# A change to a kernel

A Trainium2 kernel in Tile for eight cores. Each change is traced through the code before it is run; then its result is given, and at the end why.

## The inputs

From the reference program:

~~~python
D_MODEL = 1024
BATCH = 1
SEQ = 2048
DEPTH = 2
GRID_W = 64
CTX_LEN = 256
EPS = 1e-6
POOL_GROUPS = 4
POOL_WINDOWS = (2, 4, 8, 16)
POOL_WIDTH = D_MODEL // 4
POOL_GROUP_DIM = POOL_WIDTH // POOL_GROUPS
HEAD_DIM = 128
N_Q_HEADS = (D_MODEL - POOL_WIDTH) // HEAD_DIM
N_KV_HEADS = 2
ATT_WIDTH = N_Q_HEADS * HEAD_DIM
KV_WIDTH = N_KV_HEADS * HEAD_DIM
Q_BLOCK = 128
ROPE_THETA = 10000.0
ROPE_FREQS = HEAD_DIM // 4
EVEN_SPLITS = (POOL_WIDTH, 2 * POOL_WIDTH, 2 * POOL_WIDTH + ATT_WIDTH,
               2 * POOL_WIDTH + ATT_WIDTH + KV_WIDTH, 2 * POOL_WIDTH + ATT_WIDTH + 2 * KV_WIDTH)
EVEN_IN = 2 * POOL_WIDTH + 2 * ATT_WIDTH + 2 * KV_WIDTH
EVEN_MIX = POOL_WIDTH + ATT_WIDTH
HY_ORDER = 2
HY_WIDTH = 3 * D_MODEL // 4
HY_EMB = 33
HY_BANDS = (HY_EMB - 1) // 2
HY_HIDDEN = 64
HY_DECAY_TARGET = 1e-2
HY_FAST_DECAY = 0.3
HY_SLOW_DECAY = 1.5
FN_WIDTH = D_MODEL - HY_WIDTH
ODD_IN = (HY_ORDER + 2) * HY_WIDTH + 2 * FN_WIDTH
ODD_MIX = HY_WIDTH + FN_WIDTH
~~~

## The kernel

This version passes the check below. Parts that the changes do not touch are left out, as marked.

~~~python
import math
import numpy as np
import ml_dtypes
import concourse.bass as bass
import concourse.tile as tile
from concourse import mybir
BF = mybir.dt.bfloat16
FH = mybir.dt.float16
F32 = mybir.dt.float32
ALU = mybir.AluOpType
ACTF = mybir.ActivationFunctionType
AX = mybir.AxisListType
RG = [list(range(8))]
# ... lines 14 to 73 left out
def _fft_consts():
# ... lines 75 to 111 left out
    for r in range(16):
        f1 = r if r <= 8 else r - 8
        ph = 2 * np.pi * a16 * f1 / 16
# ... lines 115 to 119 left out
    for f1 in range(16):
        th = 2 * np.pi * ((b[:, None] * (f1 + 16 * f2[None, :])) % 2048) / 2048
# ... lines 122 to 126 left out
def _filter_consts():
    L = 2048
    t = np.linspace(0.0, 1.0, L, dtype=np.float32).astype(np.float64)[:, None]
    w = (2.0 * math.pi * np.arange(L) / L)[:, None]
    f = np.linspace(1e-4, 15, 16, dtype=np.float32).astype(np.float64)[None, :]
    emb = np.concatenate([t, np.cos(f * w), -np.sin(f * w)], -1)
    rev = (L - np.arange(L)) % L
    e2 = np.concatenate([emb.T, emb[rev].T], 0)
# ... lines 135 to 137 left out
    mx, mn = math.log(1e-2) / 0.3, math.log(1e-2) / 1.5
# ... lines 139 to 148 left out
def _fn_cs():
    k = np.arange(256)
    th = 2 * np.pi * (np.outer(k, k) % 256) / 256
    n = 1.0 / math.sqrt(2048.0 * 256.0)
    return np.stack([np.cos(th) * n, np.sin(th) * n], 1).reshape(256, 512)
def kernel(tc, ins, outs):
# ... lines 155 to 158 left out
    pid = nc.partition_id()
# ... lines 160 to 171 left out
    d_emb = inl("c_emb", embc)
    d_dec = inl("c_dec", dec)
    d_fcs = inl("c_fcs", _fn_cs())
    x, ctx = ins["x"], ins["ctx"]
# ... lines 176 to 178 left out
    with ExitStack() as st:
# ... lines 180 to 182 left out
        wk = st.enter_context(tc.sbuf_pool(name="work", bufs=2))
        dp = st.enter_context(tc.tile_pool(name="dram", bufs=1, space=bass.MemoryType.DRAM))
        pp = st.enter_context(tc.psum_pool(name="psum", bufs=1))
        def ps(shape, dt=F32, tag="s", name="ps"):
            bufs = {"s": 5, "t": 2, "o": 1}[tag]
            return pp.tile(shape, dt, tag=tag, name=name, bufs=bufs)
        def T(shape, dt=BF, name="t", tag=None, pool=None, **kw):
            return (pool or cp).tile(shape, dt, name=name, tag=tag or name, **kw)
        def RING(shape, name, dt=BF):
            return cp.tile(shape, dt, name=name, tag="ring", bufs=4)
        def BIG(shape, name, dt=BF):
            return cp.tile(shape, dt, name=name, tag="big6", bufs=4)
# ... lines 195 to 200 left out
        def dump(name, ap):
            if dbg is not None and name in dbg:
                shape = list(ap.shape)
                d = nc.dram_tensor("dbg_" + name, shape, ap.dtype)
                nc.sync.dma_start(out=d[tuple(slice(None) for _ in shape)], in_=ap)
        man = ExitStack()
        man.enter_context(tc.manual_schedule(engines={mybir.EngineType.PE, mybir.EngineType.Activation, mybir.EngineType.DVE, mybir.EngineType.Pool, mybir.EngineType.SP}))
        sync = nc.sync
        cc_raw = T([128, 2, 8], name="cc_raw")
        bm = T([1, 2, 384], name="bm")
        nc.scalar.dma_start(out=cc_raw[:, 0, :], in_=ins["c"][0, :].rearrange("(p k) -> p k", k=8))
        nc.scalar.dma_start(out=cc_raw[:, 1, :], in_=ins["c_ctx"][:].rearrange("(p k) -> p k", k=8))
# ... lines 213 to 218 stand in the diff
        sync.dma_start(out=cxt[:], in_=ctx[0, :, :])
        sm = T([128, 832], name="sm")
        sync.dma_start(out=sm[:], in_=d_sm[:, :])
        rows = T([95, 128], name="rows")
        sync.dma_start(out=rows[0:16, :], in_=ins["norm_g"][:, :].rearrange("l (k p) -> (l k) p", p=128))
        sync.dma_start(out=rows[90:91, :], in_=ins["q_norm_g"][:, :])
        sync.dma_start(out=rows[91:92, :], in_=ins["k_norm_g"][:, :])
# ... lines 226 to 249 stand in the diff
        def rpow(out_ap, ss_ap, inv_n, post=1.0):
            p, n = ss_ap.shape
            tmp = wk.tile([128, 16], F32, name="rpt")
            nc.vector.tensor_scalar(tmp[:p, :n], ss_ap, inv_n, 1e-6, op0=ALU.mult, op1=ALU.add)
            if post == 1.0:
# ... lines 255 to 260 left out
        nc.scalar.activation(cth[:], cc_raw[:], ACTF.Tanh, scale=0.5)
        cth2 = wk.tile([128, 2, 8], F32, name="cth2")
        nc.vector.tensor_scalar(cth2[:], cth[:], 0.5, 0.5, op0=ALU.mult, op1=ALU.add)
        cc = T([128, 8, 2], name="cc")
        nc.vector.tensor_tensor(cc[:].rearrange("p k s -> p s k"), cth2[:], cc_raw[:], op=ALU.mult)
        modp = T([128, 2, 2, 8, 2], F32, name="modp")
        gateb = T([128, 2, 1024], FH, name="gateb")
# ... lines 268 to 274 stand in the diff
            nc.vector.tensor_copy(m_loc[:], pm[:])
            return m_loc
        def modulate_x(l, m_loc):
            m_all = T([2, 8, 384], FH, name="m_all%d" % l, tag=("bigB", "hkT")[l])
            m_alls[l] = m_all
            with tc.collective(replica_groups=RG, shared_outs=[m_all[:]], sems=1) as c_:
                inc = c_.remote_dma_broadcast_einops(m_all[:], m_loc[:], remote_sem=c_.sems[0], repeat="R p f -> S p R f")
                c_.wait_inc(c_.sems[0], inc, acquire=[m_all[:]])
        def mrow(l, t):
# ... lines 284 to 290 stand in the diff
            sc1 = wk.tile([128, 8, 2], F32, name="sc1")
            nc.vector.tensor_scalar(sc1[:], pm[:, 8:16, :], 1.0, None, op0=ALU.add)
            nc.vector.tensor_tensor(modp[:, l, 1, :, :], sc1[:], prm[:, l * 8:(l + 1) * 8].unsqueeze(2).to_broadcast([128, 8, 2]), op=ALU.mult)
        def gates(l):
            for hh in range(2):
                pm = ps([128, 512], tag="t")
                for t in range(4):
# ... lines 298 to 305 stand in the diff
        nc.scalar.activation(sq_junk[0:32, :], cxt[:], ACTF.Square, accum_out=ss[0:32, 2:3])
        rs = T([128, 4], F32, name="rs")
        rpow(rs[:, 0:3], ss[:, 0:3], 1.0 / 1024)
        modulate_x(0, m_loc0)
        nc.gpsimd.memset(Wkv[0:1, 0, 256:257], 0.0)
        sync.dma_start(out=Wkv[:, :, 256:512], in_=w0v[:, :, 1536:1792])
# ... lines 312 to 319 stand in the diff
        nc.vector.tensor_copy(IDH[:], ID)
        IDF = T([128, 128], F32, name="IDF")
        nc.vector.tensor_copy(IDF[:], ID)
        prm = T([128, 95], F32, name="prm")
        pp_ = ps([128, 95], BF, tag="o")
        nc.tensor.transpose(pp_[:], rows[:], ID[0:95, 0:95])
        nc.vector.tensor_copy(prm[:], pp_[:])
        xn = T([128, 2, 1024], FH, name="xn", tag="yT")
        for q in range(2):
# ... lines 329 to 334 stand in the diff
            pt = ps([128, 2, 288], FH)
            pts.append(pt)
            for kk in range(2):
                k = k2 * 2 + kk
                for q in range(2):
                    nc.tensor.transpose(pt[:, kk, q * 128:(q + 1) * 128], xn[:, q, k * 128:(k + 1) * 128], IDH[:])
                nc.tensor.transpose(pt[:, kk, 256:288], cxn[:, k * 128:(k + 1) * 128], IDH[0:32, 0:32])
        modparams(0)
        for k2 in range(4):
            for kk in range(2):
                k = k2 * 2 + kk
                for (c0, c1, s_) in ((0, 256, 0), (256, 288, 1)):
                    if kk == 0:
                        nc.scalar.activation(hT[:, k, c0:c1], pts[k2][:, kk, c0:c1], ACTF.Identity, bias=modp[:, 0, 0, k, s_:s_ + 1], scale=modp[:, 0, 1, k, s_:s_ + 1])
                    else:
                        nc.vector.tensor_scalar(hT[:, k, c0:c1], pts[k2][:, kk, c0:c1], modp[:, 0, 1, k, s_:s_ + 1], modp[:, 0, 0, k, s_:s_ + 1], op0=ALU.mult, op1=ALU.add)
        dump("hT", hT[:])
        qg = prm[:, 90:92]
        Ct = T([128, 2, 288], F32, name="Ct", tag="Ct")
        rotg = T([128, 2, 128], FH, name="rotg")
# ... lines 355 to 357 left out
        KV = T([128, 1088], FH, name="KV", tag="KV")
# ... lines 359 to 363 left out
        for h in range(2):
# ... lines 365 to 368 left out
            kb = wk.tile([128, 288], FH, name="qb", tag="qb")
            nc.scalar.copy(kb[:], pk[:])
            sq = wk.tile([128, 288], BF, name="qsq", tag="qsq")
            nc.scalar.activation(sq[:], pk[:], ACTF.Square)
            kbs.append(kb)
            sqs.append(sq)
        def vproj(t, c0, n, out_ap, eng):
            m = 128 if t < 2 else 32
            pv = ps([128, 256], tag="t")
            for k in range(8):
                nc.tensor.matmul(pv[0:m, :], hT[:, k, t * 128:t * 128 + m], Wkv[:, k, c0:c0 + 256], start=(k == 0), stop=(k == 7))
# ... lines 380 to 384 left out
        for h in range(2):
            pr = ps([128, 288])
            nc.tensor.matmul(pr[:], rotg[:, 1, :], kbs[h][:], start=True, stop=True)
            for t in range(3):
                n = 128 if t < 2 else 32
                nc.tensor.matmul(kss[0:n, h * 3 + t:h * 3 + t + 1], sqs[h][:, t * 128:t * 128 + n], ones_b[:, 0:1], start=True, stop=True)
# ... lines 391 to 394 left out
            nc.gpsimd.tensor_tensor(kk_t[:, h, :], t1[:], t2[:], op=ALU.add)
# ... lines 396 to 400 left out
        cv = T([32, 256], FH, name="cv")
        vproj(2, 256, 256, cv[:], 0)
        ed_in = dp.tile([48, 256], FH, name="ed_in")
        ed_out = dp.tile([8, 48, 256], FH, name="ed_out")
        sync.dma_start(out=ed_in[0:32, :], in_=cv[:])
        av = T([128, 2, 256], FH, name="av")
# ... lines 407 to 418 left out
        KVa = T([128, 8, 1088], FH, name="KVa", tag="bigB")
        gates(0)
        edv = ed_out[:, :, :].rearrange("r a b -> (r a b)")
        with tc.collective(replica_groups=RG, shared_outs=[KVa[:], edv], sems=2) as c_:
            i1 = c_.remote_dma_broadcast_einops(KVa[:], KV[:], remote_sem=c_.sems[0], repeat="R p f -> S p R f")
            i2 = c_.remote_dma_broadcast_einops(edv, ed_in[:, :].rearrange("a b -> (a b)"), remote_sem=c_.sems[1], repeat="R c -> S (R c)")
            c_.wait_inc(c_.sems[0], i1, acquire=[KVa[:]])
            c_.wait_inc(c_.sems[1], i2, acquire=[edv])
        nc.gpsimd.memset(wm[0:1, 1, 0, 0:1], 0.0)
        sync.dma_start(out=wm[:, 1, :, :], in_=ins["w_mod"][1, :, :].rearrange("(p k) n -> p k n", k=8))
        qT = T([128, 6, 256], FH, name="qT", tag="qT")
        qss = ps([128, 16], tag="o")
        pend = None
        def q_rest(h, pk, kb, sq):
            pr = ps([128, 256])
            nc.tensor.matmul(pr[:], rotg[:, 0, :], kb[:, 0:256], start=True, stop=True)
            for t in range(2):
                nc.tensor.matmul(qss[:, h * 2 + t:h * 2 + t + 1], sq[:, t * 128:(t + 1) * 128], ones_b[:, 0:1], start=True, stop=True)
# ... lines 437 to 440 left out
            nc.vector.tensor_tensor(qT[:, h, :], t1[:, 0:256], t2[:, 0:256], op=ALU.add)
        for h in range(6):
# ... lines 443 to 445 left out
            kb = wk.tile([128, 288], FH, name="qb", tag="qb")
            nc.scalar.copy(kb[:, 0:256], pk[:])
            sq = wk.tile([128, 288], BF, name="qsq", tag="qsq")
            nc.scalar.activation(sq[:, 0:256], pk[:], ACTF.Square)
# ... lines 450 to 461 left out
        CV = T([128, 2, 256], FH, name="CV")
        for t in range(2):
            sync.dma_start(out=CV[:, t, :], in_=ed_out[t * 4:(t + 1) * 4, 0:32, :])
        halo = T([128, 256], FH, name="halo")
        sync.dma_start(out=halo[:], in_=ed_out[:, 32:48, :])
        pw = T([128, 2, 128], name="pw")
        nc.gpsimd.memset(pw[:], 0.0)
# ... lines 469 to 483 stand in the diff
        sync.dma_start(out=mskt[:], in_=d_msk[bass.ds(pid, 1), :, :].rearrange("o p f -> (o p) f"))
        def silu2(out_ap, in_ps, n, tag):
            th = wk.tile([128, 512], F32, name="sth", tag="sth")
            nc.scalar.activation(th[:, 0:n], in_ps, ACTF.Tanh, scale=0.5)
            nc.vector.scalar_tensor_tensor(out_ap, th[:, 0:n], 1.0, in_ps, op0=ALU.add, op1=ALU.mult)
# ... lines 489 to 498 left out
        yT = T([128, 8, 256], FH, name="yT", tag="yT")
        psc = T([128, 2], F32, name="psc")
        nc.vector.tensor_scalar(psc[:], prm[:, 88:90], 0.5, None, op0=ALU.mult)
        def u_bg(t, c0, c1):
            pv = ps([128, 512], tag="t")
            for k in range(8):
                nc.tensor.matmul(pv[:, 0:c1 - c0], hT[:, k, t * 128:(t + 1) * 128], Wb[:, k, c0:c1], start=(k == 0), stop=(k == 7))
            silu2(bg[:, t, c0:c1], pv[:, 0:c1 - c0], c1 - c0, "bg")
        def u_ag(g):
            pv = ps([128, 256], tag="t")
            for k in range(8):
                nc.tensor.matmul(pv[:], wap[:, k * 256 + g * 128:k * 256 + (g + 1) * 128], hT[:, k, 0:256], start=(k == 0), stop=(k == 7))
            silu2(ag[:, g, :], pv[:], 256, "ag")
        def u_pool(cg):
            pd = ps([128, 256], tag="t")
            for gi in range(2):
                g = cg * 2 + gi
                for t in range(3):
                    lh = av[:, t, g * 64:(g + 1) * 64] if t < 2 else halo[:, g * 64:(g + 1) * 64]
                    nc.tensor.matmul(pd[gi * 64:(gi + 1) * 64, :], lh, plb[:, g, t, :], start=(t == 0), stop=(t == 2))
            dT = wk.tile([128, 256], FH, name="dT", tag="qb")
            nc.scalar.copy(dT[:], pd[:])
# ... lines 521 to 570 stand in the diff
        sync.dma_start(out=wap[:, 2048:5120], in_=d_pool[bass.ds(pid, 1), :, :].rearrange("o p f -> (o p) f"))
        FB = T([128, 17, 3, 128], name="FB")
        sync.dma_start(out=FB[:].rearrange("p a b c -> p (a b c)"), in_=d_fb[:, :])
        wov = ins["ev_w_out"][0, :, :].rearrange("(k p) n -> p k n", p=128)
        wo0 = []
        for hh in range(2):
            w_ = RING([128, 8, 512], "wo0")
            sync.dma_start(out=w_[:], in_=wov[:, :, hh * 512:(hh + 1) * 512])
            wo0.append(w_)
        w1v = ins["od_w_in"][0, :, :].rearrange("(k p) n -> p k n", p=128)
        W1 = {}
        def ldw1(nm, c0, c1):
            W1[nm] = RING([128, 8, c1 - c0], "W1" + nm)
# ... lines 584 to 589 stand in the diff
                nc.tensor.matmul(sb[:, o:o + 256], qT[:, h, q * 128:(q + 1) * 128], kap, start=True, stop=True)
            return sb
        class Step:
            pass
        def att_max(s_, b):
            n = 512 if b < 4 else 256
            nc.vector.reduce_max(s_.mx5[:, b:b + 1], s_.S[b][:, 0:n], axis=AX.X)
        def att_bias(s_):
            mx = wk.tile([128, 2], F32, name="mx")
            hq = s_.h * 2 + s_.q
# ... lines 600 to 610 stand in the diff
            s_ = Step()
            s_.h, s_.q, s_.S = h, q, []
            s_.mx5 = wk.tile([128, 8], F32, name="mx5")
            return s_
        def att_T(s_, g3):
            if g3 == 0:
                s_.PT = BIG([128, 18, 128], "PT", FH)
            pt = ps([128, 6, 128], FH, tag="t")
            for i in range(6):
                kt = g3 * 6 + i
                nc.tensor.transpose(pt[:, i, :], s_.P[:, kt * 128:(kt + 1) * 128], IDH[:])
            return pt
        def att_pv(s_):
            po = ps([128, 128], tag="o")
            for kt in range(18):
                nc.tensor.matmul(po[:], s_.PT[:, kt, :], vtile(s_.h // 3, kt), start=(kt == 0), stop=(kt == 17))
            s_.po = po
        def att_norm(s_):
            li = wk.tile([128, 2], F32, name="li")
            nc.vector.reduce_sum(li[:, 0:1], s_.l5[:, 0:5], axis=AX.X)
            nc.vector.reciprocal(li[:, 1:2], li[:, 0:1])
# ... lines 632 to 644 stand in the diff
            att_max(cur, b)
# ... lines 646 to 652 stand in the diff
                    nxt.S.append(att_mm(nxt.h, nxt.q, b))
# ... lines 654 to 675 stand in the diff
            smax(4)
# ... lines 677 to 733 stand in the diff
        fcs = T([128, 2, 512], name="fcs", tag="cxt")
        nc.sync.dma_start(out=fcs[:], in_=d_fcs[:, :].rearrange("(k p) n -> p k n", p=128))
        fw = T([128, 2, 256], name="fw", tag="uF")
        nc.sync.dma_start(out=fw[:], in_=ins["fn_w"][0, :, :].rearrange("(k p) n -> p k n", p=128))
# ... lines 738 to 745 left out
        for q in range(2):
            sqj = wk.tile([128, 1024], BF, name="sqj", tag="sqj")
            nc.scalar.activation(sqj[:], x1[:, q, :], ACTF.Square, accum_out=ss1[:, q:q + 1])
        rs1 = T([128, 2], F32, name="rs1")
        rpow(rs1[:], ss1[:], 1.0 / 1024)
        xn1 = T([128, 2, 1024], FH, name="xn1", tag="yT")
        for q in range(2):
            nc.vector.tensor_scalar(xn1[:, q, :], x1[:, q, :], rs1[:, q:q + 1], None, op0=ALU.mult)
        Ee = T([8, 2, 1024], FH, name="Ee", tag="xt")
        with tc.collective(replica_groups=RG, shared_outs=[Ee[:]], sems=1) as c_:
            i1 = c_.remote_dma_broadcast_einops(Ee[:, 0, :], xn1[0:1, 0, :], remote_sem=c_.sems[0], repeat="R p d -> S (R p) d")
            i2 = c_.remote_dma_broadcast_einops(Ee[:, 1, :], xn1[127:128, 1, :], remote_sem=c_.sems[0], repeat="R p d -> S (R p) d")
            c_.wait_inc(c_.sems[0], i1 + i2, acquire=[Ee[:]])
        hT1 = T([128, 8, 258], FH, name="hT1", tag="hT")
        for k2 in range(4):
            pt = ps([128, 2, 256], FH, tag="t")
            for kk in range(2):
                k = k2 * 2 + kk
                for q in range(2):
                    nc.tensor.transpose(pt[:, kk, q * 128:(q + 1) * 128], xn1[:, q, k * 128:(k + 1) * 128], IDH[:])
            for kk in range(2):
                k = k2 * 2 + kk
                if kk == 0:
                    nc.scalar.activation(hT1[:, k, 1:257], pt[:, kk, :], ACTF.Identity, bias=modp[:, 1, 0, k, 0:1], scale=modp[:, 1, 1, k, 0:1])
                else:
                    nc.vector.tensor_scalar(hT1[:, k, 1:257], pt[:, kk, :], modp[:, 1, 1, k, 0:1], modp[:, 1, 0, k, 0:1], op0=ALU.mult, op1=ALU.add)
# ... lines 772 to 778 left out
        nc.vector.tensor_tensor(e2[:], e1[:], modp[:, 1, 0, :, 0:1].to_broadcast([128, 8, 2]), op=ALU.add)
        nc.vector.tensor_tensor(hT1[:, :, 0:258:257], e2[:], mskt[:].unsqueeze(1).to_broadcast([128, 8, 2]), op=ALU.mult)
# ... lines 781 to 785 left out
        gt = T([128, 8, 256], name="gt", tag="xt")
        Fd = dp.tile([64, 2048], BF, name="Fd")
        def a2a(src, nj, dst):
            dview = dst[:, :].rearrange("(j i) t -> j i t", i=16)
            with tc.collective(replica_groups=RG, shared_outs=[dview], sems=1) as c_:
                i1 = c_.remote_dma_broadcast_einops(dview, src, remote_sem=c_.sems[0], rearrange="R (S i) j t -> S j i (R t)", sizes={"S": 8, "i": 16, "R": 8})
                c_.wait_inc(c_.sems[0], i1, acquire=[dview])
        def conv_group(g):
            U = T([128, 6, 256], name="U%d" % g, tag=("qT", "bg", "qT")[g])
            for j in range(6):
                p_ = proj(("v", "x1", "x2")[g], j * 128, 0, 258)
                jj = g * 6 + j
                t1 = wk.tile([128, 256], F32, name="cv1", tag="qt1")
                nc.scalar.activation(t1[:], p_[:, 1:257], ACTF.Identity, bias=prm[:, 70 + jj:71 + jj], scale=prm[:, 34 + jj:35 + jj])
                t2 = wk.tile([128, 256], F32, name="cv2", tag="qt2")
                nc.vector.scalar_tensor_tensor(t2[:], p_[:, 0:256], prm[:, 16 + jj:17 + jj], t1[:], op0=ALU.mult, op1=ALU.add)
                nc.vector.scalar_tensor_tensor(U[:, j, :], p_[:, 2:258], prm[:, 52 + jj:53 + jj], t2[:], op0=ALU.mult, op1=ALU.add)
            D = dp.tile([96, 2048], BF, name="D%d" % g)
# ... lines 804 to 812 left out
        uF = T([128, 2, 256], name="uF", tag="uF")
        for j in range(2):
            p_ = proj("f", j * 128, 1, 257)
            evac(uF[:, j, :], p_[:, 0:256])
        PQ = T([128, 4, 256], name="PQ", tag="KV")
        for j in range(4):
            p_ = ps([128, 256])
            for k in range(2):
                nc.tensor.matmul(p_[:], FM[:, k, j * 128:(j + 1) * 128], uF[:, k, :], start=(k == 0), stop=(k == 1))
# ... lines 822 to 826 left out
        Kf = T([128, 17, 2, 192], name="Kf", tag="Kf")
        for o in range(2):
            hkT = T([128, 24, 128], name="hkT", tag="hkT")
            nc.gpsimd.dma_start(out=hkT[:], in_=hkd[o][:, :].rearrange("(q c) (a b) -> (c a) q b", c=4, b=128))
            Yk = BIG([128, 32, 96], "Yk")
            for g4 in range(6):
                py = ps([128, 4, 4, 32], tag="t")
                for i in range(4):
                    nc.tensor.matmul(py[:, i, :, :].rearrange("p c r -> p (c r)"), hkT[:, g4 * 4 + i, :], FA32, start=True, stop=True)
# ... lines 836 to 854 left out
        for hh in range(2):
            w_ = RING([128, 8, 512], "wo1")
            nc.sync.dma_start(out=w_[:], in_=ins["od_w_out"][0, :, :].rearrange("(k p) n -> p k n", p=128)[:, :, hh * 512:(hh + 1) * 512])
# ... lines 858 to 860 left out
        Rsrc = dp.tile([128, 2048], BF, name="Rsrc")
        Rdst = dp.tile([1024, 256], BF, name="Rdst")
        if True:
            YF = BIG([128, 16, 64], "YF")
# ... lines 865 to 869 left out
            OF = BIG([32, 128, 16], "OF")
# ... lines 871 to 888 left out
            for o in range(2):
                Y = BIG([128, 32, 96], "Y")
# ... lines 891 to 895 left out
                U = BIG([128, 96, 32], "Uu")
                for f2_ in range(9):
# ... lines 898 to 902 left out
                    zb = wk.tile([128, 2, 2, 96], BF, name="zb", tag="qb")
                    nc.scalar.copy(zb[:, 0:nf], pz[:, 0:nf])
                    Ko = Kf[:, fs[0]:fs[0] + nf, :, o * 96:(o + 1) * 96]
                    A = wk.tile([128, 2, 2, 96], BF, name="pA", tag="qsq")
                    nc.vector.tensor_tensor(A[:, 0:nf], zb[:, 0:nf], Ko, op=ALU.mult)
                    B = wk.tile([128, 2, 2, 96], BF, name="pB", tag="qt1")
                    nc.vector.tensor_tensor(B[:, 0:nf, 0, :], zb[:, 0:nf, 0, :], Ko[:, :, 1, :], op=ALU.mult)
                    nc.gpsimd.tensor_tensor(B[:, 0:nf, 1, :], zb[:, 0:nf, 1, :], Ko[:, :, 0, :], op=ALU.mult)
                    Pp = wk.tile([128, 2, 2, 96], BF, name="pP", tag="qt2")
                    nc.vector.tensor_tensor(Pp[:, 0:nf, 0, :], A[:, 0:nf, 0, :], A[:, 0:nf, 1, :], op=ALU.subtract)
                    nc.vector.tensor_tensor(Pp[:, 0:nf, 1, :], B[:, 0:nf, 0, :], B[:, 0:nf, 1, :], op=ALU.add)
# ... lines 914 to 926 left out
                UT = BIG([128, 24, 128], "UT")
                for g8 in range(3):
                    pt = ps([128, 8, 128], BF, tag="t")
                    for i in range(8):
                        q = g8 * 8 + i
                        nc.tensor.transpose(pt[:, i, :], U[:, q * 4:(q + 1) * 4, :].rearrange("p c r -> p (c r)"), ID)
                    evac(UT[:, g8 * 8:(g8 + 1) * 8, :], pt[:])
                Xg = Zx1 if o == 0 else Zx2
                zn = BIG([128, 12, 128], "zn%d" % o)
                for g3 in range(3):
                    pz = ps([128, 4, 128])
                    for hh in range(2):
                        nc.tensor.matmul(pz[hh * 64:(hh + 1) * 64, :, :].rearrange("p a b -> p (a b)"), WI, UT[:, g3 * 8 + hh:g3 * 8 + 8:2, :], start=True, stop=True)
# ... lines 940 to 944 left out
            with tc.collective(replica_groups=RG, shared_outs=[rv], sems=1) as c_:
                i1 = c_.remote_dma_broadcast_einops(rv, Rsrc[:, :].rearrange("(j i) t -> j i t", i=16), remote_sem=c_.sems[0], rearrange="R j i (S t) -> S (R i) j t", sizes={"S": 8, "R": 8})
                c_.wait_inc(c_.sems[0], i1, acquire=[rv])
            yr = BIG([128, 8, 256], "yr")
            nc.sync.dma_start(out=yr[:], in_=rv)
            yT1 = T([128, 8, 256], name="yT1", tag="yT")
# ... lines 951 to 957 stand in the diff
            nc.tensor.matmul(pf[:], ones_b[0:1, :], fgr[0:1, hh * 512:(hh + 1) * 512], start=True, stop=True)
            evac(fgb[:, hh * 512:(hh + 1) * 512], pf[:])
        ss2 = T([128, 2], F32, name="ss2")
        rs2 = T([128, 2], F32, name="rs2")
        for q in range(2):
            x2 = BIG([128, 1024], "x2", F32)
            fin = BIG([128, 1024], "fin")
            for hh in range(2):
                pw_ = ps([128, 512])
                for k in range(8):
                    nc.tensor.matmul(pw_[:], yT1[:, k, q * 128:(q + 1) * 128], wo1[hh][:, k, :], start=(k == 0), stop=(k == 7))
                tg = wk.tile([128, 512], F32, name="tg", tag="tg")
                nc.vector.tensor_tensor(tg[:], pw_[:], gateb[:, 1, hh * 512:(hh + 1) * 512], op=ALU.mult)
                nc.vector.tensor_tensor(x2[:, hh * 512:(hh + 1) * 512], tg[:], x1[:, q, hh * 512:(hh + 1) * 512], op=ALU.add)
            sqj = wk.tile([128, 1024], BF, name="sqj", tag="sqj")
            nc.scalar.activation(sqj[:], x2[:], ACTF.Square, accum_out=ss2[:, q:q + 1])
            rpow(rs2[:, q:q + 1], ss2[:, q:q + 1], 1.0 / 1024)
            nc.vector.scalar_tensor_tensor(fin[:], x2[:], rs2[:, q:q + 1], fgb[:], op0=ALU.mult, op1=ALU.mult)
            fall = T([128, 8, 1024], name="fall", tag="bigB")
            with tc.collective(replica_groups=RG, shared_outs=[fall[:]], sems=1) as c_:
                i1 = c_.remote_dma_broadcast_einops(fall[:], fin[:], remote_sem=c_.sems[0], repeat="R p d -> S p R d")
                c_.wait_inc(c_.sems[0], i1, acquire=[fall[:]])
# ... lines 980 to 987 left out
~~~

## The check

Each version is built for the chip and then run in the instruction-level simulator with its race detector on. The run must end, and the outputs must be finite and agree with the reference within bounds. A version can fail by a data race, a semaphore race, a deadlock, NaN or inf, wrong values, a read of memory that it has not written, or a refusal by the build. The simulator fills memory that was never written with NaN and refuses most reads of bytes that still belong to an earlier tile. Tile gives a tile its slot at its first write; tiles of one tag take their slots in the order in which the code first writes them, while other ready work may be reordered; a deadlock over slots is found when the kernel is built.

## Change 1, to the kernel above

~~~diff
--- before.py
+++ after.py
@@ -213,6 +213,13 @@
         wm = RING([128, 2, 8, 384], "wm")
         sync.dma_start(out=wm[:, 0, :, :], in_=ins["w_mod"][0, :, :].rearrange("(p k) n -> p k n", k=8))
         sync.dma_start(out=bm[:], in_=ins["b_mod"][:, :].unsqueeze(0))
+        emb = wk.tile([33, 2, 2, 256], BF, name="emb", tag="sqj")
+        sync.dma_start(out=emb[:].rearrange("p a b c -> p (a b c)"), in_=d_emb[bass.ds(pid, 1), :, :].rearrange("o p f -> (o p) f"))
+        w1s = T([33, 64], name="w1s")
+        w2s = T([128, 64], name="w2s")
+        sync.dma_start(out=w1s[:], in_=ins["hy_w1"][0, :, :])
+        for i in range(2):
+            sync.dma_start(out=w2s[64 * i:64 * (i + 1), :], in_=ins["hy_w2"][0, :, :])
         xt = T([128, 2, 1024], name="xt", tag="xt")
         sync.dma_start(out=xt[:], in_=x[0, :, :].rearrange("(q p) d -> p q d", p=128))
         cxt = T([32, 1024], name="cxt", tag="cxt")
@@ -226,24 +233,16 @@
         for a, nm in enumerate(("hy_freq", "hy_b1", "hy_b2")):
             for i in range(2):
                 nc.gpsimd.dma_start(out=rows[92 + a:93 + a, 64 * i:64 * (i + 1)], in_=ins[nm][0:1, :])
-        sync.dma_start(out=rows[16:70, :], in_=ins["hy_conv_w"][0, :, :].rearrange("t (j p) -> (t j) p", p=128))
-        sync.dma_start(out=rows[70:88, :], in_=ins["hy_conv_b"][0, :].rearrange("(j p) -> j p", p=128))
-        sync.dma_start(out=rows[88:90, :], in_=ins["pool_scale"][0, :].rearrange("(j p) -> j p", p=128))
         FA16, FA32, WI, FG, ID, rot = sm[:, 0:256], sm[:, 256:384], sm[:, 384:448], sm[:, 448:576], sm[:, 576:704], sm[:, 704:832]
         w0v = ins["ev_w_in"][0, :, :].rearrange("(k p) n -> p k n", p=128)
         Wkv = RING([128, 8, 768], "Wkv")
         sync.dma_start(out=Wkv[:, :, 0:256], in_=w0v[:, :, 1280:1536])
-        emb = wk.tile([33, 2, 2, 256], BF, name="emb", tag="sqj")
-        sync.dma_start(out=emb[:].rearrange("p a b c -> p (a b c)"), in_=d_emb[bass.ds(pid, 1), :, :].rearrange("o p f -> (o p) f"))
-        w1s = T([33, 64], name="w1s")
-        w2s = T([128, 64], name="w2s")
-        sync.dma_start(out=w1s[:], in_=ins["hy_w1"][0, :, :])
-        for i in range(2):
-            sync.dma_start(out=w2s[64 * i:64 * (i + 1), :], in_=ins["hy_w2"][0, :, :])
         ones_b = T([128, 128], name="ones_b")
         nc.vector.memset(ones_b[:], 1.0)
         nhalf = T([128, 16], F32, name="nhalf")
         nc.vector.memset(nhalf[:], -0.5)
+        ss = T([128, 4], F32, name="ss")
+        nc.vector.memset(ss[:, 2:3], 1.0)
         selg = T([2, 128], FH, name="selg")
         nc.vector.memset(selg[:], 0.0)
         nc.vector.memset(selg[0:1, :], 1.0)
@@ -268,7 +267,7 @@
         m_alls = [None, None]
         def modulate_mm(l):
             m_loc = T([2, 384], FH, name="m_loc%d" % l)
-            pm = ps([2, 384], tag="o")
+            pm = ps([2, 384], tag="t")
             for k in range(8):
                 nc.tensor.matmul(pm[:], cc[:, k, :], wm[:, l, k, :], start=(k == 0), stop=False)
             nc.tensor.matmul(pm[:], ones_b[0:1, 0:2], bm[0:1, l, :], start=False, stop=True)
@@ -284,7 +283,7 @@
             n0 = t * 128
             return m_alls[l][0:2, n0 // 384, n0 % 384:n0 % 384 + 128]
         def modparams(l):
-            pm = ps([128, 16, 2], tag="o")
+            pm = ps([128, 16, 2], tag="t")
             for t in range(16):
                 nc.tensor.matmul(pm[:, t, :], mrow(l, t), IDH[0:2, 0:2], start=True, stop=True)
             nc.vector.tensor_copy(modp[:, l, 0, :, :], pm[:, 0:8, :])
@@ -298,8 +297,6 @@
                     nc.tensor.matmul(pm[:, t * 128:(t + 1) * 128], selg[:], mrow(l, 16 + hh * 4 + t), start=True, stop=True)
                 nc.scalar.copy(gateb[:, l, hh * 512:(hh + 1) * 512], pm[:])
         m_loc0 = modulate_mm(0)
-        ss = T([128, 4], F32, name="ss")
-        nc.vector.memset(ss[:, 2:3], 1.0)
         sq_junk = wk.tile([128, 1024], BF, name="sqj", tag="sqj")
         for q in range(2):
             nc.scalar.activation(sq_junk[:], xt[:, q, :], ACTF.Square, accum_out=ss[:, q:q + 1])
@@ -312,8 +309,22 @@
         sync.dma_start(out=Wkv[:, :, 512:768], in_=w0v[:, :, 0:256])
         cs = T([128, 2, 288], F32, name="cs", tag="cs")
         sync.dma_start(out=cs[:], in_=d_cs[bass.ds(pid, 1), :, :].rearrange("o p (a t) -> p (o a) t", a=2))
+        w3s = T([128, 2, 96], name="w3s")
+        sk0 = T([1, 2, 96], name="sk0")
+        for o in range(2):
+            for i in range(2):
+                c0 = (o * 2 + i) * 768
+                sync.dma_start(out=w3s[64 * i:64 * (i + 1), o, :].rearrange("p (j i) -> p j i", i=16),
+                               in_=ins["hy_w3"][0, :, c0:c0 + 768].rearrange("p (j s) -> p j s", s=128)[:, :, bass.ds(pid * 16, 16)])
+            sync.dma_start(out=sk0[:, o, :].rearrange("p (j i) -> p j i", i=16),
+                           in_=ins["hy_skip"][0, o:o + 1, :].rearrange("p (j s) -> p j s", s=128)[:, :, bass.ds(pid * 16, 16)])
+        sync.dma_start(out=rows[16:70, :], in_=ins["hy_conv_w"][0, :, :].rearrange("t (j p) -> (t j) p", p=128))
+        sync.dma_start(out=rows[70:88, :], in_=ins["hy_conv_b"][0, :].rearrange("(j p) -> j p", p=128))
+        sync.dma_start(out=rows[88:90, :], in_=ins["pool_scale"][0, :].rearrange("(j p) -> j p", p=128))
         Wq = RING([128, 8, 768], "Wq")
         sync.dma_start(out=Wq[:], in_=w0v[:, :, 512:1280])
+        decay = T([96, 2, 2048], name="decay", tag="x1")
+        sync.dma_start(out=decay[:].rearrange("p a b -> p (a b)"), in_=d_dec[bass.ds(pid, 1), :, :].rearrange("o p f -> (o p) f"))
         Wb = RING([128, 8, 768], "Wb")
         sync.dma_start(out=Wb[:], in_=w0v[:, :, 1792:2560])
         IDH = T([128, 128], FH, name="IDH")
@@ -329,6 +340,43 @@
             nc.vector.tensor_scalar(xn[:, q, :], xt[:, q, :], rs[:, q:q + 1], None, op0=ALU.mult)
         cxn = T([32, 1024], FH, name="cxn", tag="cxn")
         nc.vector.tensor_scalar(cxn[:], cxt[:], rs[0:32, 2:3], None, op0=ALU.mult)
+        def u_h2a():
+            fpf_ = fpf
+            nc.vector.tensor_scalar(fpf_[:, 0:1], prm[:, 92:93], 1.0 / (2 * math.pi), None, op0=ALU.mult)
+            nc.vector.tensor_scalar(fpf_[:, 1:3], prm[:, 93:95], fpf_[:, 0:1], None, op0=ALU.mult)
+            p1 = ps([128, 256], tag="t")
+            for i in range(2):
+                for hl in range(2):
+                    nc.tensor.matmul(p1[64 * i:64 * (i + 1), :], w1s[:], emb[:, i, hl, :], start=(hl == 0), stop=(hl == 1))
+            sin_layer(h1f[:], p1[:], 1)
+            nc.vector.tensor_copy(h1h[:], h1f[:])
+            nc.vector.tensor_tensor(h1l[:], h1f[:], h1h[:], op=ALU.subtract)
+        def u_h2b():
+            p2 = ps([128, 256], tag="t")
+            for i in range(2):
+                sl = slice(64 * i, 64 * (i + 1))
+                nc.tensor.matmul(p2[sl, :], w2s[sl, :], h1h[sl, :], start=True, stop=False)
+                nc.tensor.matmul(p2[sl, :], w2s[sl, :], h1l[sl, :], start=False, stop=True)
+            sin_layer(h2l[:], p2[:], 2)
+        fpf = T([128, 4], F32, name="fpf")
+        MAGIC = 12582912.0
+        def sin_layer(out_t, pmm, bcol):
+            u = wk.tile([128, 256], F32, name="fu", tag="sth")
+            nc.vector.tensor_scalar(u[:], pmm, fpf[:, 0:1], fpf[:, bcol:bcol + 1], op0=ALU.mult, op1=ALU.add)
+            r = wk.tile([128, 256], F32, name="fr", tag="tg")
+            nc.vector.tensor_scalar(r[:], u[:], MAGIC, None, op0=ALU.add)
+            nc.vector.scalar_tensor_tensor(u[:], r[:], MAGIC, u[:], op0=ALU.subtract, op1=ALU.subtract)
+            nc.scalar.activation(out_t, u[:], ACTF.Sin, scale=-6.2831850)
+        h1f = wk.tile([128, 256], F32, name="h1f", tag="tg")
+        h1h = T([128, 256], name="h1h")
+        h1l = T([128, 256], name="h1l", tag="cv")
+        h2l = T([128, 256], name="h2l", tag="uF")
+        u_h2a()
+        u_h2b()
+        h2a = T([128, 8, 256], name="h2a", tag="Kf")
+        with tc.collective(replica_groups=RG, shared_outs=[h2a[:]], sems=1) as c_:
+            inc = c_.remote_dma_broadcast_einops(h2a[:], h2l[:], remote_sem=c_.sems[0], repeat="R p f -> S p R f")
+            c_.wait_inc(c_.sems[0], inc, acquire=[h2a[:]])
         hT = T([128, 8, 288], FH, name="hT", tag="hT")
         pts = []
         for k2 in range(4):
@@ -469,15 +517,6 @@
         for g in range(4):
             o = (g % 2) * 64
             sync.dma_start(out=pw[o:o + 64, g // 2, o:o + 64], in_=ins["pool_w"][0, g, :, :])
-        w3s = T([128, 2, 96], name="w3s")
-        sk0 = T([1, 2, 96], name="sk0")
-        for o in range(2):
-            for i in range(2):
-                c0 = (o * 2 + i) * 768
-                sync.dma_start(out=w3s[64 * i:64 * (i + 1), o, :].rearrange("p (j i) -> p j i", i=16),
-                               in_=ins["hy_w3"][0, :, c0:c0 + 768].rearrange("p (j s) -> p j s", s=128)[:, :, bass.ds(pid * 16, 16)])
-            sync.dma_start(out=sk0[:, o, :].rearrange("p (j i) -> p j i", i=16),
-                           in_=ins["hy_skip"][0, o:o + 1, :].rearrange("p (j s) -> p j s", s=128)[:, :, bass.ds(pid * 16, 16)])
         selt = T([8, 4], name="selt")
         sync.dma_start(out=selt[:], in_=d_sel[bass.ds(pid, 1), :, :].rearrange("o p f -> (o p) f"))
         mskt = T([128, 2], F32, name="mskt")
@@ -521,50 +560,8 @@
             py = ps([128, 256], tag="t")
             nc.tensor.matmul(py[:], pw[:, cg, :], dT[:], start=True, stop=True)
             nc.vector.scalar_tensor_tensor(yT[:, cg, :], py[:], psc[:, cg:cg + 1], ag[:, cg, :], op0=ALU.mult, op1=ALU.mult)
-        def u_mod1a():
-            ml[0] = modulate_mm(1)
-        def u_h2a():
-            fpf_ = fpf
-            nc.vector.tensor_scalar(fpf_[:, 0:1], prm[:, 92:93], 1.0 / (2 * math.pi), None, op0=ALU.mult)
-            nc.vector.tensor_scalar(fpf_[:, 1:3], prm[:, 93:95], fpf_[:, 0:1], None, op0=ALU.mult)
-            p1 = ps([128, 256], tag="t")
-            for i in range(2):
-                for hl in range(2):
-                    nc.tensor.matmul(p1[64 * i:64 * (i + 1), :], w1s[:], emb[:, i, hl, :], start=(hl == 0), stop=(hl == 1))
-            sin_layer(h1f[:], p1[:], 1)
-            nc.vector.tensor_copy(h1h[:], h1f[:])
-            nc.vector.tensor_tensor(h1l[:], h1f[:], h1h[:], op=ALU.subtract)
-        def u_h2b():
-            p2 = ps([128, 256], tag="t")
-            for i in range(2):
-                sl = slice(64 * i, 64 * (i + 1))
-                nc.tensor.matmul(p2[sl, :], w2s[sl, :], h1h[sl, :], start=True, stop=False)
-                nc.tensor.matmul(p2[sl, :], w2s[sl, :], h1l[sl, :], start=False, stop=True)
-            sin_layer(h2l[:], p2[:], 2)
-        fpf = T([128, 4], F32, name="fpf")
-        MAGIC = 12582912.0
-        def sin_layer(out_t, pmm, bcol):
-            u = wk.tile([128, 256], F32, name="fu", tag="sth")
-            nc.vector.tensor_scalar(u[:], pmm, fpf[:, 0:1], fpf[:, bcol:bcol + 1], op0=ALU.mult, op1=ALU.add)
-            r = wk.tile([128, 256], F32, name="fr", tag="tg")
-            nc.vector.tensor_scalar(r[:], u[:], MAGIC, None, op0=ALU.add)
-            nc.vector.scalar_tensor_tensor(u[:], r[:], MAGIC, u[:], op0=ALU.subtract, op1=ALU.subtract)
-            nc.scalar.activation(out_t, u[:], ACTF.Sin, scale=-6.2831850)
-        h1f = wk.tile([128, 256], F32, name="h1f", tag="tg")
-        h1h = T([128, 256], name="h1h")
-        h1l = T([128, 256], name="h1l", tag="cv")
-        h2l = T([128, 256], name="h2l", tag="uF")
-        u_h2a()
-        u_h2b()
-        h2a = T([128, 8, 256], name="h2a", tag="Kf")
-        m_loc1 = modulate_mm(1)
-        m_all1 = T([2, 8, 384], FH, name="m_all1", tag="hkT")
-        m_alls[1] = m_all1
-        with tc.collective(replica_groups=RG, shared_outs=[h2a[:], m_all1[:]], sems=2) as c_:
-            inc = c_.remote_dma_broadcast_einops(h2a[:], h2l[:], remote_sem=c_.sems[0], repeat="R p f -> S p R f")
-            inc2 = c_.remote_dma_broadcast_einops(m_all1[:], m_loc1[:], remote_sem=c_.sems[1], repeat="R p f -> S p R f")
-            c_.wait_inc(c_.sems[0], inc, acquire=[h2a[:]])
-            c_.wait_inc(c_.sems[1], inc2, acquire=[m_all1[:]])
+        def u_mod1():
+            modulate_x(1, modulate_mm(1))
         wap = RING([128, 5120], "wap")
         sync.dma_start(out=wap[:, 0:2048].rearrange("p (k n) -> p k n", k=8), in_=w0v[:, :, 256:512])
         plb = wap[:, 2048:5120].rearrange("p (a b c) -> p a b c", a=4, b=3)
@@ -584,6 +581,37 @@
             nc.sync.dma_start(out=W1[nm][:], in_=w1v[:, :, c0:c1])
         ldw1("v", 0, 768)
         ldw1("f", 3072, 3584)
+        u_bg(0, 0, 512)
+        u_bg(0, 512, 768)
+        psk = ps([96, 2], tag="o")
+        for o in range(2):
+            nc.tensor.matmul(psk[:, o:o + 1], sk0[0:1, o, :], ones_b[0:1, 0:1], start=True, stop=True)
+        skt = T([96, 2], F32, name="skt")
+        nc.vector.tensor_copy(skt[:], psk[:])
+        hkd = [dp.tile([96, 4096], BF, name="hkd%d" % o) for o in range(2)]
+        nrm = T([96, 2, 4], F32, name="nrm")
+        for o in range(2):
+            hk = [BIG([96, 2048], "hk") for i in range(2)]
+            for i in range(2):
+                for ch in range(4):
+                    p3 = ps([96, 512])
+                    nc.tensor.matmul(p3[:], w3s[64 * i:64 * (i + 1), o, :], h2a[64 * i:64 * (i + 1), ch * 2:(ch + 1) * 2, :].rearrange("p a b -> p (a b)"), start=True, stop=True)
+                    nc.vector.tensor_tensor(hk[i][:, ch * 512:(ch + 1) * 512], p3[:], decay[:, i, ch * 512:(ch + 1) * 512], op=ALU.mult)
+                hj = wk.tile([96, 1024], BF, name="hj", tag="sqj")
+                for c2 in range(2):
+                    nc.scalar.activation(hj[:], hk[i][:, c2 * 1024:(c2 + 1) * 1024], ACTF.Abs, accum_out=nrm[:, o, i * 2 + c2:i * 2 + c2 + 1])
+            nr = wk.tile([96, 4], F32, name="nr")
+            nc.vector.reduce_sum(nr[:, 0:1], nrm[:, o, :], axis=AX.X)
+            nc.vector.tensor_scalar(nr[:, 1:2], nr[:, 0:1], 1e-6, None, op0=ALU.add)
+            nc.vector.reciprocal(nr[:, 2:3], nr[:, 1:2])
+            k0 = wk.tile([96, 1], F32, name="k0")
+            nc.vector.scalar_tensor_tensor(k0[:], hk[0][:, 0:1], nr[:, 2:3], skt[:, o:o + 1], op0=ALU.mult, op1=ALU.add)
+            for i in range(2):
+                nc.vector.tensor_scalar(hk[i][:], hk[i][:], nr[:, 2:3], None, op0=ALU.mult)
+            nc.vector.tensor_copy(hk[0][:, 0:1], k0[:])
+            nc.vector.memset(hk[1][:, 0:1], 0.0)
+            for i in range(2):
+                nc.gpsimd.dma_start(out=hkd[o][:, i * 2048:(i + 1) * 2048], in_=hk[i][:])
         def att_mm(h, q, b):
             sb = ps([128, 512])
             for (o, kap) in kslice(h // 3, b):
@@ -600,11 +628,12 @@
             nc.vector.reduce_max(mx[:, 0:1], s_.mx5[:, 0:5], axis=AX.X)
             nc.vector.tensor_scalar(mx[:, 1:2], mx[:, 0:1], nrq[:, hq:hq + 1], None, op0=ALU.mult)
             s_.mx = mx
-        def att_exp(s_):
+        def att_exp(s_, b0, b1):
             hq = s_.h * 2 + s_.q
-            s_.P = BIG([128, 2304], "P", FH)
-            s_.l5 = wk.tile([128, 8], F32, name="l5")
-            for b in range(5):
+            if b0 == 0:
+                s_.P = BIG([128, 2304], "P", FH)
+                s_.l5 = wk.tile([128, 8], F32, name="l5")
+            for b in range(b0, b1):
                 n = 512 if b < 4 else 256
                 nc.scalar.activation(s_.P[:, b * 512:b * 512 + n], s_.S[b][:, 0:n], ACTF.Exp, bias=s_.mx[:, 1:2], scale=rq[:, hq:hq + 1], accum_out=s_.l5[:, b:b + 1])
         def new_step(h, q):
@@ -632,13 +661,22 @@
             s_.yb = wk.tile([128, 128], FH, name="yb")
             nc.vector.scalar_tensor_tensor(s_.yb[:], s_.po[:], li[:, 1:2], bg[:, s_.q, s_.h * 128:(s_.h + 1) * 128], op0=ALU.mult, op1=ALU.mult)
         def att_yT(s_):
-            pt = ps([128, 128], FH, tag="t")
+            pt = ps([128, 128], FH, tag="o")
             nc.tensor.transpose(pt[:], s_.yb[:], IDH[:])
             nc.scalar.activation(yT[:, 2 + s_.h, s_.q * 128:(s_.q + 1) * 128], pt[:], ACTF.Copy, scale=0.5)
+        x1 = T([128, 2, 1024], F32, name="x1")
+        def u_wo(q, hh, n2):
+            c0 = hh * 512 + n2 * 256
+            pw_ = ps([128, 256], tag="t")
+            for k in range(8):
+                nc.tensor.matmul(pw_[:], yT[:, k, q * 128:(q + 1) * 128], wo0[hh][:, k, n2 * 256:(n2 + 1) * 256], start=(k == 0), stop=(k == 7))
+            tg = wk.tile([128, 512], F32, name="tg", tag="tg")
+            nc.vector.tensor_tensor(tg[:, 0:256], pw_[:], gateb[:, 0, c0:c0 + 256], op=ALU.mult)
+            nc.gpsimd.tensor_tensor(x1[:, q, c0:c0 + 256], tg[:, 0:256], xt[:, q, c0:c0 + 256], op=ALU.add)
         steps = [(h, q) for q in range(2) for h in range(6)]
-        fill = {0: [lambda: u_bg(0, 0, 512)], 1: [lambda: u_bg(0, 512, 768)], 2: [lambda: u_ag(0)], 3: [lambda: u_ag(1)],
-                4: [lambda: u_bg(1, 0, 512)], 5: [lambda: u_bg(1, 512, 768)], 6: [lambda: u_pool(0)], 7: [lambda: u_pool(1)],
-                8: [lambda: modparams(1)], 9: [lambda: gates(1)]}
+        fill = {1: [u_mod1], 2: [lambda: u_bg(1, 0, 256)], 3: [lambda: u_bg(1, 256, 512)], 4: [lambda: u_bg(1, 512, 768)],
+                5: [lambda: u_ag(0)], 6: [lambda: u_ag(1)], 7: [lambda: u_pool(0)], 8: [lambda: u_pool(1)],
+                9: [lambda: modparams(1), lambda: gates(1)], 10: [lambda: u_wo(0, 0, 0), lambda: u_wo(0, 0, 1)], 11: [lambda: u_wo(0, 1, 0), lambda: u_wo(0, 1, 1)]}
         cur = new_step(*steps[0])
         for b in range(5):
             cur.S.append(att_mm(cur.h, cur.q, b))
@@ -646,7 +684,7 @@
         att_bias(cur)
         prev = None
         for i_ in range(len(steps)):
-            att_exp(cur)
+            att_exp(cur, 0, 2)
             nxt = new_step(*steps[i_ + 1]) if i_ + 1 < len(steps) else None
             def smm(b):
                 if nxt:
@@ -654,22 +692,23 @@
             def smax(b):
                 if nxt:
                     att_max(nxt, b)
-            if i_ == 0:
-                for f in fill.get(0, []):
-                    f()
+            for f in fill.get(i_, []):
+                f()
+            att_exp(cur, 2, 5)
             smm(0)
             smm(1)
             smax(0)
             p0 = att_T(cur, 0)
-            if prev is not None:
-                att_yT(prev)
             smax(1)
             nc.vector.tensor_copy(cur.PT[:, 0:6, :], p0[:])
+            if prev is not None:
+                att_norm(prev)
+                att_yT(prev)
             smm(2)
             p1 = att_T(cur, 1)
             smax(2)
+            nc.vector.tensor_copy(cur.PT[:, 6:12, :], p1[:])
             smm(3)
-            nc.vector.tensor_copy(cur.PT[:, 6:12, :], p1[:])
             smax(3)
             smm(4)
             p2 = att_T(cur, 2)
@@ -677,57 +716,17 @@
             if nxt:
                 att_bias(nxt)
             nc.scalar.copy(cur.PT[:, 12:18, :], p2[:])
-            if i_ > 0:
-                for f in fill.get(i_, []):
-                    f()
             att_pv(cur)
-            att_norm(cur)
             prev = cur
             cur = nxt
+        att_norm(prev)
         att_yT(prev)
         dump("yT", yT[:])
         man.close()
         man = st.enter_context(tc.manual_schedule(engines={mybir.EngineType.SP}))
-        decay = T([96, 2, 2048], name="decay", tag="bigB")
-        nc.sync.dma_start(out=decay[:].rearrange("p a b -> p (a b)"), in_=d_dec[bass.ds(pid, 1), :, :].rearrange("o p f -> (o p) f"))
-        psk = ps([96, 2])
-        for o in range(2):
-            nc.tensor.matmul(psk[:, o:o + 1], sk0[0:1, o, :], ones_b[0:1, 0:1], start=True, stop=True)
-        skt = T([96, 2], F32, name="skt")
-        nc.vector.tensor_copy(skt[:], psk[:])
-        hkd = [dp.tile([96, 4096], BF, name="hkd%d" % o) for o in range(2)]
-        nrm = T([96, 2, 4], F32, name="nrm")
-        for o in range(2):
-            hk = [BIG([96, 2048], "hk") for i in range(2)]
-            for i in range(2):
-                for ch in range(4):
-                    p3 = ps([96, 512])
-                    nc.tensor.matmul(p3[:], w3s[64 * i:64 * (i + 1), o, :], h2a[64 * i:64 * (i + 1), ch * 2:(ch + 1) * 2, :].rearrange("p a b -> p (a b)"), start=True, stop=True)
-                    nc.vector.tensor_tensor(hk[i][:, ch * 512:(ch + 1) * 512], p3[:], decay[:, i, ch * 512:(ch + 1) * 512], op=ALU.mult)
-                hj = wk.tile([96, 1024], BF, name="hj", tag="sqj")
-                for c2 in range(2):
-                    nc.scalar.activation(hj[:], hk[i][:, c2 * 1024:(c2 + 1) * 1024], ACTF.Abs, accum_out=nrm[:, o, i * 2 + c2:i * 2 + c2 + 1])
-            nr = wk.tile([96, 4], F32, name="nr")
-            nc.vector.reduce_sum(nr[:, 0:1], nrm[:, o, :], axis=AX.X)
-            nc.vector.tensor_scalar(nr[:, 1:2], nr[:, 0:1], 1e-6, None, op0=ALU.add)
-            nc.vector.reciprocal(nr[:, 2:3], nr[:, 1:2])
-            k0 = wk.tile([96, 1], F32, name="k0")
-            nc.vector.scalar_tensor_tensor(k0[:], hk[0][:, 0:1], nr[:, 2:3], skt[:, o:o + 1], op0=ALU.mult, op1=ALU.add)
-            for i in range(2):
-                nc.gpsimd.tensor_scalar(hk[i][:], hk[i][:], nr[:, 2:3], None, op0=ALU.mult)
-            nc.vector.tensor_copy(hk[0][:, 0:1], k0[:])
-            nc.vector.memset(hk[1][:, 0:1], 0.0)
-            for i in range(2):
-                nc.gpsimd.dma_start(out=hkd[o][:, i * 2048:(i + 1) * 2048], in_=hk[i][:])
-        x1 = T([128, 2, 1024], F32, name="x1")
-        for q in range(2):
-            for hh in range(2):
-                pw_ = ps([128, 512])
-                for k in range(8):
-                    nc.tensor.matmul(pw_[:], yT[:, k, q * 128:(q + 1) * 128], wo0[hh][:, k, :], start=(k == 0), stop=(k == 7))
-                tg = wk.tile([128, 512], F32, name="tg", tag="tg")
-                nc.vector.tensor_tensor(tg[:], pw_[:], gateb[:, 0, hh * 512:(hh + 1) * 512], op=ALU.mult)
-                nc.gpsimd.tensor_tensor(x1[:, q, hh * 512:(hh + 1) * 512], tg[:], xt[:, q, hh * 512:(hh + 1) * 512], op=ALU.add)
+        for hh in range(2):
+            for n2 in range(2):
+                u_wo(1, hh, n2)
         dump("x1", x1[:])
         ldw1("g", 2304, 3072)
         ldw1("x1", 768, 1536)
@@ -951,7 +950,7 @@
             nc.vector.scalar_tensor_tensor(yT1[:], yr[:], 0.5, gt[:], op0=ALU.mult, op1=ALU.mult)
             dump("yT1", yT1[:])
         fgr = T([1, 1024], name="fgr", tag="cxn")
-        nc.gpsimd.dma_start(out=fgr[:], in_=ins["final_g"][:].unsqueeze(0))
+        nc.sync.dma_start(out=fgr[:], in_=ins["final_g"][:].unsqueeze(0))
         fgb = T([128, 1024], name="fgb", tag="cxt")
         for hh in range(2):
             pf = ps([128, 512])
~~~

### Trace

1. Hunks in order.
   - `emb` (tag "sqj" in `wk`), `w1s`, `w2s` load earlier on sync. Three `rows` loads move behind the Wkv loads. The `ss` memset moves up.
   - `modulate_mm` and `modparams` move from PSUM tag "o" to "t".
   - `w3s`, `sk0` load early. `decay` loads early under tag "x1" instead of "bigB".
   - `u_h2a`, `u_h2b` and the h2a collective run before the hT transposes; h1l is in tag "cv", h2l in "uF", h2a in "Kf".
   - The m_all1 collective becomes `u_mod1`, in fill step 1.
   - `u_bg(0,..)` and the whole hk filter block run before attention; the hk scaling moves from gpsimd to vector.
   - `att_exp` is split, `att_norm` is deferred one step, `att_yT` uses tag "o".
   - Output projection q=0 becomes `u_wo` in steps 10 and 11; q=1 follows attention.
   - `fgr` loads through sync.

2. Could the later `rows` loads close a cycle on the SP queue? They stand behind `Wkv[:, :, 256:512]`, which overlaps `nc.gpsimd.memset(Wkv[0:1, 0, 256:257], 0.0)`, itself issued after `modulate_x(0, m_loc0)`. That collective needs m_loc0, hence wm, bm, cc and ones_b, all loaded or set earlier; none reads prm. The transpose making prm then waits for rows. Rows 0:16, 16:70, 70:88, 88:90, 90, 91 and 92..94 cover all 95 partitions, all written ahead of `nc.tensor.transpose(pp_[:], rows[:], ...)`. No cycle, no gap.

3. Are the filter MLP's inputs ready in its new place? `u_h2a` reads prm columns 92..94 (copied just above), emb, w1s; `u_h2b` reads w2s. fpf, sin_layer, h1f, h1h, h1l and h2l are bound before the calls. Tag "sqj" has two slots: emb takes one and sq_junk the other; the next users are the hj tiles, after emb's last matmul. Tag "tg" has two: r of layer 1, h1f, then r of layer 2, which needs the first r released, and its last read is in layer 1. h1f is read last by the h1l subtract, earlier on DVE. Closed.

4. Tag "cv" now goes h1l first, then `cv`. h1l is 256 bf16 = 512 B, cv 256 fp16 = 512 B. h1l's last reader is a u_h2b matmul, well ahead of vproj(2, ...) on PE. Tag "uF" still has h2l ahead of fw and uF. h2a is the first user of "Kf" and Kf comes after attention. These closings are by reader order, and Tile adds the release waits.

5. `decay` in tag "x1": 2*2048*2 = 8192 B against 2*1024*4 = 8192 B for x1, so no growth. Does x1 overwrite decay too soon? decay is read by the eight multiplies per o in the hk block, all traced before attention. x1's first write is in `u_wo(0,0,0)` at step 10. decay's load stands on sync before Wb and needs nothing late. bigB now goes m_all0, KVa, fall. Closed.

6. PSUM tags: s 5 + t 2 + o 1 = 8 banks, unchanged. In `pts`, four "s" tiles are held while `modparams(0)` takes "t"; p1 and p2 have been consumed by DVE. Fine.

7. Ring, four slots: wm, Wkv, Wq, Wb, then wap, wo0, wo0, W1v, W1f. The danger: wm now lives until `u_mod1` at step 1, while wap is loaded before attention. Can SP stall on a slot that PE frees only after needing SP? If wap waits for wm, PE reaches u_mod1 through u_bg(0) (Wb), the hk block (w3s, h2a, sk0) and step 0 (qT, KVa, CV), none loaded behind wap. wm[:,1] was loaded ahead of wap on sync. W1v can wait for Wb, freed by `u_bg(1, 512, 768)` at step 4; W1f for wap, freed by `u_pool(1)` at step 8. wap is first needed at step 5 and wo0, ahead of W1v on sync, at step 10. No cycle.

8. big6, four slots: hk for o=0 takes two, o=1 two, then P0, PT0, P1, PT1. P0 waits only for the hkd stores of o=0 on the Pool queue. The hk scaling on DVE is bf16 in place with identical patterns; k0 is computed first from `hk[0][:, 0:1]` and written back after. The Trainium skill warns of partially overlapping in-place operands in the two-port modes; here each element maps onto itself. Legal and ordered.

9. Attention, step 0: ACT exp 0,1; fill.get(0) is empty; exp 2..4; PE smm(0) takes S0's slot after its exp. prev is None. PE pv writes po in "o", whose earlier user psk has been copied. Step 1: exp 0,1 of P1; u_mod1 uses one "t" bank (p2 already copied by ACT); exp 2..4; smm, att_T 0; DVE copies p0, then att_norm(prev) reads po and writes yb; PE's att_yT takes "o" once po is released. ACT evacuates it and att_pv(1) follows. Could PE block ahead of the DVE work it needs? DVE's smax(0), smax(1) and the p0 copy need only smm(0), smm(1) and att_T 0, all before att_yT on PE. No. Tiles l5, mx and mx5 have two buffers: l5 of i and i-1 are both live, i-2 is released. Last: step 11 has nxt None, then `att_norm(prev)` and `att_yT(prev)`. Closed.

10. Fill order by data. bg[:,0] is written before attention; bg[:,1] by step 4, and first read by the norm of step 6. u_ag at 5 and 6 precedes u_pool at 7 and 8. `m_alls[1]` is set at step 1, used at 9. `u_wo(0,...)` at 10 reads yT for q=0: heads 0..5 end with att_yT of step 5, issued in step 6; k=0,1 come from steps 7, 8. q=1 columns follow the final att_yT. `u_wo` column indices: hh*512 + n2*256 gives 0, 256, 512, 768, covering 1024. GpSimd adds tg and xt, both SBUF.

11. Collectives on Pool: m_all0, h2a, KVa, m_all1, the same order on each core, each with its own semaphore in its context (two for KVa). The hkd stores precede m_all1's on Pool and do not depend on it.

12. `fgr` by sync: HWDGE cannot cast, per the Trainium skill. fgr is bf16; final_g's dtype is not in the printed lines. The analogous `norm_g` and `q_norm_g` already load into bf16 rows through sync. Nothing printed shows a cast, though this stays the one unseen fact. The tag "cxn" wait is on an early reader.

13. Weighing: the riskiest change is wm kept until step 1 under the four-slot ring; it is closed by the sync order with `wm[:, 1, :, :]` loaded before wap and by PE needing nothing behind wap until step 5. decay in "x1" is closed by all its reads preceding step 10. No fault followed through, so a pass is expected, with small residual risk in the fgr dtype and slot timing.

Verdict before the run: it passes the check (chance of passing: 83 in 100).

### Result

The version passed the check.

## Why change 1 passed

A near version deadlocked:

~~~text
concourse.bass_interp.DeadlockException: Deadlock detected!
Tile wo0_650 (needed by I-651, InstDMACopy from kernel.py::575) is waiting for a slot of tag 'ring' of pool 'const' (bufs=4); all of that tag's slots are held by Wb_209, wap_643, wm_118, wo0_648.
Tile hkT_2245 (needed by I-2246, InstDMACopy from kernel.py::829) is waiting for a slot of tag 'hkT' (without tag= or offset=, a tile's tag is its name) of pool 'const' (bufs=1); all of that tag's slots are held by m_all1_891.
Tile ps_880 (needed by I-881, InstMatmult from kernel.py::272) is waiting for a slot of tag 'o' of pool 'psum' (bufs=1); all of that tag's slots are held by ps_855.
[cut]
~~~

From that version to this one:

~~~diff
--- before.py
+++ after.py
@@ -268,5 +268,5 @@
         def modulate_mm(l):
             m_loc = T([2, 384], FH, name="m_loc%d" % l)
-            pm = ps([2, 384], tag="o")
+            pm = ps([2, 384], tag="t")
             for k in range(8):
                 nc.tensor.matmul(pm[:], cc[:, k, :], wm[:, l, k, :], start=(k == 0), stop=False)
@@ -284,5 +284,5 @@
             return m_alls[l][0:2, n0 // 384, n0 % 384:n0 % 384 + 128]
         def modparams(l):
-            pm = ps([128, 16, 2], tag="o")
+            pm = ps([128, 16, 2], tag="t")
             for t in range(16):
                 nc.tensor.matmul(pm[:, t, :], mrow(l, t), IDH[0:2, 0:2], start=True, stop=True)
~~~

The easiest place to break is a fill that needs tag "o" while `po` is still held. `bufs = {"s": 5, "t": 2, "o": 1}[tag]` gives "o" one slot. `att_pv(cur)` ends each step by filling it, and its last reader is `att_norm(prev)` in the next step, traced after the fills.

The near version took "o" in `modulate_mm`. The message has tile ps_880, first written by a matmul at line 272, the one in `modulate_mm`, waiting for the slot held by ps_855. The message does not name ps_855 further, but the "o" tile traced just before `u_mod1` at step 1 is `po` of step 0. The traced order closes a loop: the matmul waits for `po` to be released. On VectorE `nc.vector.tensor_copy(m_loc[:], pm[:])` stands ahead of `att_norm`'s read of `po`, and that copy waits for the matmul. The wo0_650 line, with wm_118 holding a ring slot, and the hkT line likely follow: wm and m_all1 are freed only past `u_mod1`.

With `pm = ps([2, 384], tag="t")` the tile takes one of two slots whose holders are evacuated without `att_norm`. `modparams(1)` at step 9 had the same exposure; that stop is not run. Before attention both calls ran with no `po` alive.

The rule comes from the code's slot count and trace order, and the message confirms it.

On a chip. No chip run of this version is shown, and a pass in the simulator leaves that open.

The trace in hindsight. The forecast was right. Step 9 decided it, placing `u_mod1` on "t" and checking `att_yT` against the release of `po`. It did not say that "o" would close a loop there, nor treat `modparams(1)` in loop step 9; step 6 weighed only `modparams(0)`. Step 13 ranked the ring above it; in the near run the ring wait is likely downstream of the "o" wait. Step 12 rested on an unprinted dtype of `final_g`; the pass settles that the build accepts that load, and it settles the slot doubts of steps 7 and 8 for this checker.

To carry over. When work is moved into a software-pipelined loop, or a consumer is deferred by a step, check each single-buffer PSUM tag the moved work takes: if the held tile's last reader is traced after the moved work on the engine that evacuates it, and `manual_schedule` holds that engine to the order written, the loop closes on itself.
